# A change to a kernel

A Trainium2 kernel in raw Bass. Each change is traced through the code before it is run; then its result is given, and at the end why.

## The inputs

From the reference program:

~~~python
D_MODEL = 1024
BATCH = 1
SEQ = 512
DEPTH = 1
DEC_BATCH = 8
DEC_SEQ = 1
PAST_LEN = 256
PAGE_SIZE = 128
BRANCH_W = 512
CONV_W = BRANCH_W
CONV_K = 3
SB_HEADS = 8
SB_HEAD_DIM = 64
SB_W = SB_HEADS * SB_HEAD_DIM
SB_BIAS_INIT = -6.0
X_HEADS = 4
X_HEAD_DIM = 128
X_W = X_HEADS * X_HEAD_DIM
N_MEM = 256
N_BRANCH = 3
Q_BLOCK = 128
N_GROUPS = 4
EXPERTS_PER_GROUP = 8
N_EXPERTS = N_GROUPS * EXPERTS_PER_GROUP
TOP_K = 2
D_EXPERT = 512
MOE_BLOCK = 128
EPS = 1e-6
SPLIT_SIZES = (CONV_W, CONV_W, CONV_W, SB_W, SB_W, SB_W, X_W, N_BRANCH * D_MODEL)
SPLIT_POINTS = tuple(int(i) for i in np.cumsum(SPLIT_SIZES)[:-1])
D_IN = sum(SPLIT_SIZES)
kernel_name = 'hybrid_conv_stickbreak_memxattn_hmoe_step'
~~~

The reference program's inputs, by name, type and shape:

~~~text
x_prompt: float32 [1, 512, 1024]
x_sample: float32 [8, 1, 1024]
mem_prompt: float32 [1, 256, 1024]
cache_k: float32 [20, 128, 8, 64]
cache_v: float32 [20, 128, 8, 64]
cache_mem_k: float32 [8, 256, 4, 128]
cache_mem_v: float32 [8, 256, 4, 128]
state_conv: float32 [8, 2, 512]
page_table: int32 [8, 2]
norm1: float32 [1024]
w_in: float32 [1024, 6656]
conv_w: float32 [3, 512]
sb_bias: float32 [8]
mem_norm: float32 [1024]
w_mem_kv: float32 [1024, 1024]
q_norm: float32 [128]
k_norm: float32 [128]
w_branch: float32 [3, 512, 1024]
w_o: float32 [1024, 1024]
norm2: float32 [1024]
w_group: float32 [1024, 4]
b_group: float32 [4]
w_router: float32 [1024, 32]
b_router: float32 [32]
w1: float32 [32, 1024, 512]
w3: float32 [32, 1024, 512]
w2: float32 [32, 512, 1024]
~~~

## The kernel

This version passes the check below. Parts that the changes do not touch are left out, as marked.

~~~python
from contextlib import ExitStack
import concourse.bass as bass
from concourse import mybir
F32 = mybir.dt.float32
F32R = mybir.dt.float32r
I32 = mybir.dt.int32
ALU = mybir.AluOpType
ACT = mybir.ActivationFunctionType
AX = mybir.AxisListType
P = 128
D = 1024
SEQ = 512
NB = 8
TOK = SEQ + NB
NT = SEQ // P + 1
HALF_TOK = TOK // 2
KD = D // P
W = 512
CW = W // P
# ... lines 20 to 23 left out
PAGES = PAST // P
CONV_K = 3
NG, EPG = 4, 8
NE = NG * EPG
NR = NG + NE
DE = 512
# ... lines 30 to 40 left out
CAP = 64
EXTRA = (2 * TOK) // CAP
BLOCKS = NE + EXTRA
SLOTS = BLOCKS * CAP
# ... lines 45 to 47 left out
def build(nc, io):
    ctx = ExitStack()
    with ctx:
# ... lines 51 to 56 left out
        def place(name, region, offset, shape, dt=F32):
            return nc.alloc_sbuf_tensor_at(name, [P] + list(shape), dt, offset=at[region] + offset)
        used = [0]
        def misc(name, shape, dt=F32):
            n = 1
            for s in shape:
                n *= s
            t = place(name, "misc", used[0], shape, dt)
            used[0] += -(-4 * n // 32) * 32
            assert used[0] <= 6144, used
            return t
        def sem(name):
            return ctx.enter_context(nc.semaphore(name))
        ident = misc("ident", [P])
        tri_from = misc("tri_from", [P])
        tri_before = misc("tri_before", [P])
        ones = misc("ones", [P])
# ... lines 74 to 120 left out
        x1 = place("x1", "x", 0, [NT, D])
# ... lines 122 to 150 left out
        w1_sb = [place("w1_a", "t", 0, [KD, DE]), place("w1_b", "ws", 16384, [KD, DE])]
        w3_sb = [place("w3_a", "t", 16384, [KD, DE]), place("w3_b", "qk", 0, [KD, DE])]
        w2_sb = [place("w2_a", "ws", 0, [CW, D]), place("w2_b", "qk", 16384, [CW, D])]
        h_tok = place("h_tok", "ys", 0, [NT, D])
        norm2_bc = place("norm2_bc", "ys", 20480, [D])
        h_t = place("h_t", "xn", 0, [KD, TOK])
# ... lines 157 to 164 left out
        w_r = place("w_r", "t", 53632, [KD, NR])
        route_at = [53632 + 1152]
        def route(name, shape, dt=F32):
            n = 1
            for v in shape:
                n *= v
            t = place(name, "t", route_at[0], shape, dt)
            route_at[0] += -(-4 * n // 32) * 32
            assert route_at[0] <= 61824
            return t
# ... lines 175 to 184 left out
        one1 = route("one1", [NT, EPG])
        one2 = route("one2", [NT, EPG])
        top1 = route("top1", [NT])
        top2 = route("top2", [NT])
        gate1 = route("gate1", [NT])
        gate2 = route("gate2", [NT])
        valid = route("valid", [NT])
        rev = route("rev", [EPG])
        limits = route("limits", [TOK // CAP])
# ... lines 194 to 204 stand in the diff
        extra = misc("extra", [NE])
        extra_end = misc("extra_end", [NE])
        first_slot = misc("first_slot", [NE])
        over_slot = misc("over_slot", [NE])
# ... lines 209 to 225 stand in the diff
        def acc_pair(b):
            return bank(b, 2).rearrange("p (a n) -> p a n", a=2)[:, :, 0:HALF_TOK]
        def halves(tile):
            return tile.rearrange("p (a n) -> p a n", a=2)
        def rows(tt):
            return P if tt < NT - 1 else NB
        def tok(tt):
            return slice(tt * P, tt * P + rows(tt))
        consts = sem("consts")
        norm_ld, small_ld, mem_ld, wmem_ld, state_ld, page_ld = (sem(n) for n in (
            "norm_ld", "small_ld", "mem_ld", "wmem_ld", "state_ld", "page_ld"))
        x_ld = [sem(f"x_ld{t}") for t in range(NT)]
        dve_step, act_step, pool_step = sem("dve_step"), sem("act_step"), sem("pool_step")
        ss_init, sumsq_ok, ms_ok, sqrt_ok, xn_ok = (sem(n) for n in ("ss_init", "sumsq_ok", "ms_ok", "sqrt_ok", "xn_ok"))
        memsq_ok, memn_ok = sem("memsq_ok"), sem("memn_ok")
        MS_MEM, MS_QX, MS_MK = NT + 1, NT + 2, NT + 3
        xt_ps, xt_hi, xt_lo, xst_ps, xst_f, xst_hi, xst_lo = (sem(n) for n in (
            "xt_ps", "xt_hi", "xt_lo", "xst_ps", "xst_f", "xst_hi", "xst_lo"))
        w_ld = [sem(f"w_ld{j}") for j in range(RING)]
        split_hi, split_lo, w_used, pj_sb = (sem(n) for n in ("split_hi", "split_lo", "w_used", "pj_sb"))
        tp_ps, tp_sb = sem("tp_ps"), sem("tp_sb")
        conv_ok, u_ok, qxsq_ok, qxn_ok, qxrs_ok = (sem(n) for n in (
            "conv_ok", "u_ok", "qxsq_ok", "qxn_ok", "qxrs_ok"))
        mk_ok = sem("mk_ok")
        mk_st, kout_st, mid_st, out_st = sem("mk_st"), [sem("kout_st0"), sem("kout_st1")], sem("mid_st"), sem("out_st")
        rows_ok, key_ld = sem("rows_ok"), [sem(f"key_ld{j}") for j in range(KEY_RING)]
        val_ld, val_used = [sem("val_ld0"), sem("val_ld1")], sem("val_used")
        bq_ps, bq_used, dot_ok = sem("bq_ps"), sem("bq_used"), sem("dot_ok")
        cs_ps, cs_mx, cs_exp, cs_nrm, ct_ps, ct_sb, cy_ps, cy_sb = (sem(n) for n in (
            "cs_ps", "cs_mx", "cs_exp", "cs_nrm", "ct_ps", "ct_sb", "cy_ps", "cy_sb"))
        z_ps, z_read, ln_ok, sp_ok, sp_cut, s_ps, t_ok, t_cut, a_ok, y_ps, y_sb = (sem(n) for n in (
            "z_ps", "z_read", "ln_ok", "sp_ok", "sp_cut", "s_ps", "t_ok", "t_cut", "a_ok", "y_ps", "y_sb"))
        zs_ok, zsln_ok, zssp_ok, ss_ps, ts_ok, as_ok, yv_ok = (sem(n) for n in (
            "zs_ok", "zsln_ok", "zssp_ok", "ss_ps", "ts_ok", "as_ok", "yv_ok"))
        zm_ps, zm_mx, pm_exp, pm_ok, pmt_ps, pmt_sb, ym_sb = (sem(n) for n in (
            "zm_ps", "zm_mx", "pm_exp", "pm_ok", "pmt_ps", "pmt_sb", "ym_sb"))
# ... lines 262 to 281 stand in the diff
        def cols(b, first, n):
            return acc_all[:, b * 512 + first:b * 512 + first + n]
        ZM_AT, PMT_AT, YM_AT, SUMS_AT, YV_AT = 0, 256, 320, 0, 384
        def cut(pool, h, tile, ready, fill, done):
            pool.wait_ge(ready, h + 1)
            for kb in range(4):
                v = tile[:, h % 2, SCORE_AT[kb]:SCORE_AT[kb] + P]
                pool.affine_select(out=v, in_=v, compare_op=ALU.is_gt, fill=fill, base=0,
                                   pattern=[[1, P]], channel_multiplier=-1).then_inc(done, 1)
        block = ctx.enter_context(nc.Block())
        @block.sync
        def _(sp):
            for t in START_TILES:
                if t == NT - 1:
                    sp.dma_start(x_in[0:NB, t, :], io["x_sample"].rearrange("b s d -> (b s) d")).then_inc(x_ld[t], 16)
                else:
                    sp.dma_start(x_in[:, t, :], io["x_prompt"].rearrange("b s d -> (b s) d")[tok(t), :]).then_inc(x_ld[t], 16)
# ... lines 299 to 344 left out
            for tt in range(NT):
                sp.wait_ge(tp_sb, JOB_K + tt + 1)
                if tt < NT - 1:
                    sp.dma_start(io["k_p"][tok(tt), :], k_out[:, tt % 2, :]).then_inc(kout_st[tt % 2], 16)
# ... lines 349 to 353 left out
            w1_d = io["w1"].rearrange("e (p k) n -> e p k n", p=P)
            w3_d = io["w3"].rearrange("e (p k) n -> e p k n", p=P)
            w2_d = io["w2"].rearrange("e (p c) n -> e p c n", p=P)
            with sp.Fori(0, 2 * KD // RING) as i:
                for j in range(RING):
                    sp.wait_ge(mg_ok, RING * i + j + 3)
# ... lines 360 to 364 left out
            sp.dma_start(x1[:, 0:NT - 1, :], io["x_prompt"].rearrange("b (t p) d -> p (b t) d", p=P)).then_inc(x1_ld, 16)
            sp.dma_start(x1[0:NB, NT - 1, :], io["x_sample"].rearrange("b s d -> (b s) d")).then_inc(x1_ld, 16)
            for j in range(RING):
                n = 2 * KD + j
                sp.wait_ge(mg_ok, n + 3)
# ... lines 370 to 372 left out
            sp.dma_start(w1_sb[0][:, :, :], w1_d[0]).then_inc(w13_ld[0], 16)
            sp.dma_start(w3_sb[0][:, :, :], w3_d[0]).then_inc(w13_ld[0], 16)
            sp.wait_ge(mg_ok, GATES + 2)
            sp.dma_start(norm2_bc[:, :], io["norm2"].partition_broadcast(P)).then_inc(n2_ld, 16)
            sp.dma_start(w_r[:, :, :], io["router_w"]).then_inc(wr_ld, 16)
            sp.dma_start(w2_sb[0][:, :, :], w2_d[0]).then_inc(w2_ld[0], 16)
            sp.dma_start(w1_sb[1][:, :, :], w1_d[1]).then_inc(w13_ld[1], 16)
            sp.wait_ge(wo_ps, 2 * NT)
            sp.dma_start(w3_sb[1][:, :, :], w3_d[1]).then_inc(w13_ld[1], 16)
            sp.dma_start(w2_sb[1][:, :, :], w2_d[1]).then_inc(w2_ld[1], 16)
            with sp.Fori(0, NE // 2 - 1) as i:
                for j in range(2):
                    sp.wait_ge(up_ps, 2 * i + j + 1)
                    sp.dma_start(w1_sb[j][:, :, :], w1_d[2 * i + 2 + j]).then_inc(w13_ld[j], 16)
                    sp.dma_start(w3_sb[j][:, :, :], w3_d[2 * i + 2 + j]).then_inc(w13_ld[j], 16)
                    sp.wait_ge(y2_ps, 2 * i + j + 1)
# ... lines 389 to 401 stand in the diff
                if tt < NT - 1:
                    sp.dma_start(io["y_p"][tok(tt), :], x1[:, tt, :]).then_inc(out_st, 16)
                else:
                    sp.dma_start(io["y_s"], x1[0:NB, tt, :]).then_inc(out_st, 16)
# ... lines 406 to 410 left out
        def _(pool):
            steps_done = [0]
            def link(ins):
                steps_done[0] += 1
                ins.then_inc(pool_step, 1)
                pool.wait_ge(pool_step, steps_done[0])
            pool.memset(ident[:, :], 0.0).then_inc(pool_step, 1)
            pool.memset(tri_from[:, :], 1.0).then_inc(pool_step, 1)
            pool.memset(tri_before[:, :], 1.0).then_inc(pool_step, 1)
            steps_done[0] += 3
            pool.wait_ge(pool_step, 3)
            pool.affine_select(out=ident[:, :], in_=ident[:, :], compare_op=ALU.not_equal, fill=1.0, base=0,
                               pattern=[[-1, P]], channel_multiplier=1).then_inc(consts, 1)
            pool.affine_select(out=tri_from[:, :], in_=tri_from[:, :], compare_op=ALU.is_ge, fill=0.0, base=0,
                               pattern=[[-1, P]], channel_multiplier=1).then_inc(consts, 1)
            pool.affine_select(out=tri_before[:, :], in_=tri_before[:, :], compare_op=ALU.is_gt, fill=0.0, base=0,
                               pattern=[[1, P]], channel_multiplier=-1).then_inc(consts, 1)
            pool.memset(ones[:, :], 1.0).then_inc(consts, 1)
            pool.dma_start(page_i[:, :], io["page_table"].rearrange("b j -> (b j)").partition_broadcast(P)).then_inc(page_ld, 16)
            pool.iota(row_f[:, :], pattern=[[0, 1]], base=0, channel_multiplier=1,
                      allow_small_or_imprecise_dtypes=True).then_inc(consts, 1)
            pool.wait_ge(rows_ok, 1)
            def load_key(n):
# ... lines 434 to 437 left out
                else:
                    for j in range(PAGES):
                        pool.indirect_dma_start(
                            out=keys[:, slot, j, :], out_offset=None, in_=io["cache_k"],
                            in_offset=bass.IndirectOffsetOnAxis(ap=page_row[:, b * PAGES + j:b * PAGES + j + 1], axis=0),
                        ).then_inc(key_ld[slot], 16)
            def load_val(n):
# ... lines 445 to 450 left out
                else:
                    for j in range(PAGES):
                        pool.indirect_dma_start(
                            out=vals[:, slot, j, :], out_offset=None, in_=io["cache_v"],
                            in_offset=bass.IndirectOffsetOnAxis(ap=page_row[:, b * PAGES + j:b * PAGES + j + 1], axis=0),
# ... lines 456 to 483 left out
            pool.iota(tok_f[:, :], pattern=[[P, NT]], base=0, channel_multiplier=1,
                      allow_small_or_imprecise_dtypes=True).then_inc(pool_step, 1)
            pool.iota(steps[:, :], pattern=[[1, EXTRA]], base=0, channel_multiplier=0,
                      allow_small_or_imprecise_dtypes=True).then_inc(pool_step, 1)
            pool.iota(first_slot[:, :], pattern=[[CAP, NE]], base=0, channel_multiplier=0,
                      allow_small_or_imprecise_dtypes=True).then_inc(pool_step, 1)
            pool.iota(rev[:, :], pattern=[[-1, EPG]], base=EPG, channel_multiplier=0,
# ... lines 491 to 515 stand in the diff
                pool.tensor_copy(slot_now[0:CAP, slot:slot + 1], slot_tok[0:CAP, bass.ds(block, 1)]).then_inc(now_ok, 1)
                pool.wait_ge(now_ok, block + 1)
                pool.sem_inc(carried_pool, 1)
                pool.indirect_dma_start(
                    out=xg[0:CAP, slot, :], out_offset=None, in_=h_dram,
                    in_offset=bass.IndirectOffsetOnAxis(ap=slot_now[0:CAP, slot:slot + 1], axis=0)).then_inc(xg_ld[slot], 16)
            gather(0, 0)
            gather(1, 1)
            with pool.Fori(0, NE // 2 - 1) as i:
                for j in range(2):
                    pool.wait_ge(xgt_ps, 2 * i + j + 1)
                    gather(j, 2 * i + j + 2)
            for j in range(2):
# ... lines 529 to 547 stand in the diff
                return pe.transpose(out, in_, ident[0:k, 0:k])
            pe.wait_ge(consts, 5)
            pe.wait_ge(xn_ok, 1)
            for k in range(KD):
                mm = turn(cols(2, 384 + k * NB, NB), x_in[0:NB, NT - 1, k * P:(k + 1) * P], NB)
# ... lines 553 to 760 left out
            def suffix_sums(h):
# ... lines 762 to 764 left out
                for kb in (0, 1, 3, 2):
                    if kb == 2 and h + 1 < HEADS:
                        pe.wait_ge(z_read, h + 2)
                    mm = pe.matmul(acc_all[:, SUM_AT[kb]:SUM_AT[kb] + SEQ - kb * P], tri_from[:, :],
                                   sp_sb[:, h % 2, SCORE_AT[kb]:SCORE_AT[kb] + SEQ - kb * P], start=True, stop=(kb == 3),
                                   skip_group_check=True)
# ... lines 771 to 799 left out
            for h in range(HEADS):
# ... lines 801 to 815 left out
                if h == 0:
                    pe.wait_ge(zssp_ok, 1)
                    per = NB * HEADS
                    pe.matmul(cols(5, SUMS_AT, per), tri_from[:, :], z_sp[:, 0, :, :], start=True, stop=False,
                              skip_group_check=True)
                    pe.matmul(cols(5, SUMS_AT, per), ones[:, :], z_sp[:, 1, :, :], start=False, stop=True,
                              skip_group_check=True)
                    pe.matmul(cols(5, SUMS_AT + per, per), tri_from[:, :], z_sp[:, 1, :, :], start=True, stop=True,
                              skip_group_check=True).then_inc(ss_ps, 1)
# ... lines 825 to 838 left out
            with pe.Fori(0, KD // RING) as i:
                for j in range(RING):
                    n = 2 * KD + RING * i + j
                    pe.wait_ge(split_lo, IN_CHUNKS + n + 1)
                    pe.wait_ge(gt_sb, n)
                    three_pass(j, acc_pair(0)).then_inc(gt_ps, 1)
                    pe.wait_ge(br_ld[j], 16 * (i + 2 * KD // RING + 1))
# ... lines 846 to 891 stand in the diff
                for k in range(KD):
                    mm = turn(bank(4)[:, k * CAP:(k + 1) * CAP], xg[0:CAP, slot, k:D:KD], CAP)
                mm.then_inc(xgt_ps, 1)
                pe.wait_ge(w13_ld[slot], w13_loads)
                pe.wait_ge(xgt_sb, n + 1)
                for k in range(KD):
                    pe.matmul(bank(5)[0:CAP, :], xg_t[:, slot, k, :], w1_sb[slot][:, k, :], start=(k == 0), stop=(k == KD - 1))
                    mm = pe.matmul(bank(5)[CAP:P, :], xg_t[:, slot, k, :], w3_sb[slot][:, k, :], start=(k == 0),
# ... lines 900 to 905 left out
                pe.wait_ge(w2_ld[slot], w2_loads)
                pe.wait_ge(actt_ok, n + 1)
                pe.wait_ge(y2_sb, n + 1)
                for c in range(CW):
                    pe.matmul(bank(7)[0:CAP, :], act_t[:, slot, c, :], w2_sb[slot][:, c, 0:DE], start=(c == 0),
                              stop=(c == CW - 1))
                    mm = pe.matmul(bank(7)[CAP:P, :], act_t[:, slot, c, :], w2_sb[slot][:, c, DE:D], start=(c == 0),
                                   stop=(c == CW - 1))
                mm.then_inc(y2_ps, 1)
            with pe.Fori(0, NE // 2) as i:
                for j in range(2):
# ... lines 917 to 923 stand in the diff
        def _(act):
            steps_done = [0]
            def link(ins):
                steps_done[0] += 1
                ins.then_inc(act_step, 1)
                act.wait_ge(act_step, steps_done[0])
            act.wait_ge(ss_init, 1)
            act.activation(rs_mem[:, :], ss_mem[:, :], ACT.Sqrt).then_inc(act_step, 1)
            steps_done[0] += 1
# ... lines 933 to 946 left out
            act.sem_inc(pj_sb, 2)
            act.sem_inc(y2_sb, 1)
            for j in range(2):
                act.sem_inc(ydr_st[j], 32)
            def split(slot, loads):
                act.wait_ge(w_ld[slot], loads)
                act.activation(w_hi[:, slot, :, :], w_raw[:, slot, :, :], ACT.Copy).then_inc(split_hi, 1)
            def split_chunk(m):
                split(m % RING, 16 * (m // RING + 1))
            def copy_chunk(m, slot, place):
                act.wait_ge(w_used, m + 1)
                act.activation(halves(place), acc_pair(2 * (slot % 2)), ACT.Copy).then_inc(pj_sb, 1)
            split_chunk(0)
            act.wait_ge(xst_f, 1)
            act.activation(xn_hi[:, :, SEQ:TOK], xst_tmp[:, :, :], ACT.Copy).then_inc(xst_hi, 1)
# ... lines 962 to 1047 left out
            def stick_out(h):
                r, c = HD * (h % 2), h // 2
                act.wait_ge(y_ps, h + 1)
                act.activation(proj[r:r + HD, C0 + c, 0:SEQ], bank(5)[r:r + HD, :], ACT.Copy).then_inc(y_sb, 1)
# ... lines 1052 to 1070 left out
            with act.Fori(0, KD // RING) as i:
                for j in range(RING):
# ... lines 1073 to 1080 left out
                    act.wait_ge(mg_ok, n + 1)
                    act.activation(halves(gate_sb[:, j % 2, :]), acc_pair(0), ACT.Sigmoid).then_inc(gt_sb, 1)
            for tt in range(NT):
                n = rows(tt)
                act.wait_ge(x1_ok, 2 * tt + 2)
                if tt >= 1:
                    act.wait_ge(ss2_ok, tt)
                act.activation(junk2[0:n, :], x1[0:n, tt, :], ACT.Square, accum_out=ss2[0:n, tt:tt + 1]).then_inc(ss2_ok, 1)
                act.wait_ge(ms2_ok, tt + 1)
# ... lines 1090 to 1102 stand in the diff
            act.activation(top2[:, :], top1[:, :], ACT.Exp).then_inc(top_exp, 1)
            def block_act(slot, n, store, stored):
                act.wait_ge(upt_ps, n + 1)
                up = bank(6).rearrange("p (c t) -> p c t", c=CW)
                act.activation(gate_h[:, :, :], up[:, :, 0:CAP], ACT.Sigmoid).then_inc(sig_ok, 1)
                act.wait_ge(y2_ps, n + 1)
                act.wait_ge(ydr_st[slot], stored)
                act.activation(y_out[:, slot, :], bank(7), ACT.Copy).then_inc(y2_sb, 1)
                act.wait_ge(y2_sb, n + 2)
                for half in range(2):
                    act.dma_start(store[:, half * DE:(half + 1) * DE], y_out[half * CAP:(half + 1) * CAP, slot, :]
                                  ).then_inc(ydr_st[slot], 16)
            act.wait_ge(fill_st, 16 * (EXTRA * CAP // SEQ))
            with act.Fori(0, NE // 2) as i:
                for j in range(2):
# ... lines 1118 to 1124 stand in the diff
        def _(dve):
            steps_done = [0]
            def link(ins):
                steps_done[0] += 1
                ins.then_inc(dve_step, 1)
                dve.wait_ge(dve_step, steps_done[0])
            dve.sem_inc(mg_ok, 2)
            dve.memset(ss_mem[:, :], 1.0).then_inc(ss_init, 1)
            def mean_square(i):
# ... lines 1134 to 1136 left out
                dve.tensor_scalar(ss[0:n, t:t + 1], ss[0:n, t:t + 1], 1.0 / D, EPS, ALU.mult, ALU.add).then_inc(ms_ok, 1)
# ... lines 1138 to 1145 left out
            def rest(slot, m):
                dve.wait_ge(split_hi, m + 1)
                dve.tensor_tensor(w_lo[:, slot, :, :], w_raw[:, slot, :, :], w_hi[:, slot, :, :].bitcast(F32),
                                  ALU.subtract).then_inc(split_lo, 1)
# ... lines 1150 to 1153 left out
            dve.tensor_tensor(xst_tmp[:, :, :], cols(2, 384, KD * NB).rearrange("p (k b) -> p k b", k=KD),
                              norm1_t[:, :].unsqueeze(2).to_broadcast([P, KD, NB]), ALU.mult).then_inc(xst_f, 1)
            rest_chunk(0)
            dve.wait_ge(xst_hi, 1)
            dve.tensor_tensor(xn_lo[:, :, SEQ:TOK], xst_tmp[:, :, :], xn_hi[:, :, SEQ:TOK].bitcast(F32),
                              ALU.subtract).then_inc(xst_lo, 1)
            rest_chunk(1)
            for k in range(KD):
                dve.wait_ge(xt_hi, k + 1)
                dve.scalar_tensor_tensor(out=xn_lo[:, k, 0:SEQ], in0=bank(4 + k % 4), scalar=norm1_t[:, k:k + 1],
                                         in1=xn_hi[:, k, 0:SEQ].bitcast(F32), op0=ALU.mult, op1=ALU.subtract).then_inc(xt_lo, 1)
# ... lines 1165 to 1341 left out
            for h in range(HEADS):
# ... lines 1343 to 1350 left out
                if h == 6:
# ... lines 1352 to 1354 left out
                    for r in range(2):
                        pr = slice(r * HD, (r + 1) * HD)
                        last = dve.tensor_copy(proj[pr, C0:C0 + CW, SEQ:TOK], outs[pr, :, :, r])
                    last.then_inc(yv_ok, 1)
# ... lines 1359 to 1361 left out
                if h == 0:
# ... lines 1363 to 1365 left out
                    dve.tensor_tensor(zs_flat, zs_flat, cols(5, SUMS_AT, 2 * per).rearrange("p (j n) -> p j n", j=2), ALU.subtract).then_inc(ts_ok, 1)
            with dve.Fori(0, KD // RING) as i:
                for j in range(RING):
# ... lines 1369 to 1380 left out
                    dve.tensor_tensor(total, total, gate, ALU.add).then_inc(mg_ok, 1)
            dve.wait_ge(x1_ld, 32)
            dve.wait_ge(n2_ld, 16)
            for tt in range(NT):
                n = rows(tt)
                for half in range(2):
                    q = 2 * tt + half
                    dve.wait_ge(wo_ps, q + 1)
                    v = x1[0:n, tt, half * 512:(half + 1) * 512]
                    dve.tensor_tensor(v, v, bank(q % 4)[0:n, :], ALU.add).then_inc(x1_ok, 1)
                dve.wait_ge(ss2_ok, tt + 1)
                dve.tensor_scalar(rs2[0:n, tt:tt + 1], ss2[0:n, tt:tt + 1], 1.0 / D, EPS, ALU.mult, ALU.add).then_inc(ms2_ok, 1)
                dve.wait_ge(rt2_ok, tt + 1)
                link(dve.reciprocal(rs2[0:n, tt:tt + 1], rs2[0:n, tt:tt + 1]))
                dve.scalar_tensor_tensor(out=h_tok[0:n, tt, :], in0=x1[0:n, tt, :], scalar=rs2[0:n, tt:tt + 1],
                                         in1=norm2_bc[0:n, :], op0=ALU.mult, op1=ALU.mult).then_inc(h_ok, 1)
# ... lines 1397 to 1402 stand in the diff
            link(dve.tensor_tensor(logits[:, 0:NT - 1, :], lg[:, 0:NT - 1, :], bc(rbias_bc[:, :].unsqueeze(1), [P, NT - 1, NR]), ALU.add))
            link(dve.tensor_tensor(logits[0:NB, NT - 1, :], lg[0:NB, NT - 1, :], rbias_bc[0:NB, :], ALU.add))
            link(dve.tensor_reduce(g_top[:, :], logits[:, :, 0:NG], AX.X, ALU.max))
            dve.tensor_tensor(g_tmp[:, :, :], logits[:, :, 0:NG], bc(g_top[:, :].unsqueeze(2), [P, NT, NG]),
                              ALU.subtract).then_inc(lg_max, 1)
            def first_best(one, values, best, tmp, n):
                link(dve.tensor_tensor(tmp, values, bc(best.unsqueeze(2), [P, NT, n]), ALU.is_equal))
                link(dve.tensor_tensor(tmp, tmp, bc(rev[:, EPG - n:EPG].unsqueeze(1), [P, NT, n]), ALU.mult))
                link(dve.tensor_reduce(best, tmp, AX.X, ALU.max))
                link(dve.tensor_tensor(one, tmp, bc(best.unsqueeze(2), [P, NT, n]), ALU.is_equal))
            dve.wait_ge(lg_exp, 1)
# ... lines 1414 to 1417 left out
            for tt in range(NT):
                last = dve.tensor_tensor(e_all[:, tt, :, :], logits[:, tt, NG:NR].rearrange("p (g x) -> p g x", g=NG),
# ... lines 1420 to 1425 left out
            link(dve.scalar_tensor_tensor(out=e_in[:, :, :], in0=one1[:, :, :], scalar=-1e30, in1=e_in[:, :, :],
                                          op0=ALU.mult, op1=ALU.add))
            link(dve.tensor_reduce(top2[:, :], e_in[:, :, :], AX.X, ALU.max))
            link(dve.tensor_tensor(top1[:, :], top2[:, :], gate1[:, :], ALU.subtract))
            first_best(one2[:, :, :], e_in[:, :, :], top2[:, :], e_tmp[:, :, :], EPG)
            dve.sem_inc(top_ok, 1)
            for pick, one in ((pick1, one1), (pick2, one2)):
                for tt in range(NT):
                    last = dve.tensor_tensor(pick[:, tt, :, :], bc(g_one[:, tt, :].unsqueeze(2), [P, NG, EPG]),
# ... lines 1435 to 1441 stand in the diff
            link(dve.reciprocal(gate1[:, :], gate1[:, :]))
# ... lines 1443 to 1449 stand in the diff
            link(dve.tensor_tensor(low_part[:, :, :], low_tri[:, :, :], bc(extra[:, :].unsqueeze(1), [P, NE, NE]), ALU.mult))
            link(dve.tensor_reduce(over_slot[:, :], low_part[:, :, :], AX.X, ALU.add))
            link(dve.tensor_tensor(extra_end[:, :], over_slot[:, :], extra[:, :], ALU.add))
            link(dve.tensor_scalar(over_slot[:, :], over_slot[:, :], float(CAP), float((NE - 1) * CAP), ALU.mult, ALU.add))
            link(dve.tensor_tensor(over_slot[:, :], over_slot[:, :], first_slot[:, :], ALU.subtract))
            rank = bank(1)[:, 0:NT * NE].rearrange("p (t e) -> p t e", t=NT)
            link(dve.tensor_tensor(dest[:, :, :], rank, bc(first_slot[:, :].unsqueeze(1), [P, NT, NE]), ALU.add))
# ... lines 1457 to 1467 stand in the diff
            link(dve.tensor_scalar(over_cnt[:, :], over_cnt[:, :], float(NE - 1), None, ALU.min))
            link(dve.tensor_copy(over_i[:, 0:EXTRA], over_cnt[:, :]))
            dve.tensor_copy(over_i[:, EXTRA:EXTRA + 1], extra_end[:, NE - 1:NE]).then_inc(over_ok, 1)
            dve.wait_ge(ids_ps, 1)
            dve.tensor_copy(slot_tok[0:CAP, :], bank(3)[0:CAP, 0:BLOCKS]).then_inc(ids_ok, 1)
            def block_dve(slot, n):
                dve.wait_ge(xgt_ps, n + 1)
# ... lines 1475 to 1479 left out
                dve.tensor_tensor(gate_h[:, :, :], gate_h[:, :, :], up[:, :, 0:CAP], ALU.mult).then_inc(half_ok, 1)
                dve.wait_ge(half_ok, n + 1)
                dve.tensor_tensor(act_t[:, slot, :, :], gate_h[:, :, :], up[:, :, CAP:P], ALU.mult).then_inc(actt_ok, 1)
            with dve.Fori(0, NE // 2) as i:
                for j in range(2):
# ... lines 1485 to 1499 stand in the diff
    "cache_mem_k": None, "cache_mem_v": None, "state_conv": None, "page_table": None, "norm1": None, "w_in": None,
    "conv_w": None, "sb_bias": None, "mem_norm": None, "w_mem_kv": None, "q_norm": None, "k_norm": None,
    "w_branch": None, "w_o": None, "norm2": None, "router_w": None, "router_b": None, "w1": None, "w3": None, "w2": None,
}
OUTS = (
    ("y_p", (1, SEQ, D)), ("y_s", (NB, 1, D)), ("k_p", (1, SEQ, HEADS, HD)), ("v_p", (1, SEQ, HEADS, HD)),
# ... lines 1506 to 1513 left out
def kernel(**inputs):
# ... lines 1515 to 1535 left out
    for name in INS:
        v = np.ascontiguousarray(a[name])
        arrays["in_" + name] = v
        io[name] = nc.dram_tensor("in_" + name, v.shape, mybir.dt.from_np(v.dtype), kind="ExternalInput").ap()
    for name, shape in OUTS:
        io[name] = nc.dram_tensor("out_" + name, shape, F32, kind="ExternalOutput").ap().rearrange(FLAT[name])
# ... lines 1542 to 1544 left out
~~~

## The check

Each version is built for the chip and then run in the instruction-level simulator with its race detector on. The run must end, and the outputs must be finite and agree with the reference within bounds. A version can fail by a data race, a semaphore race, a deadlock, NaN or inf, wrong values, a read of memory that it has not written, or a refusal by the build. The simulator fills memory that was never written with NaN and refuses most reads of bytes that still belong to an earlier tile.

## Change 1, to the kernel above

~~~diff
--- before.py
+++ after.py
@@ -194,11 +194,14 @@
         over_part = route("over_part", [NE, TOK // CAP])
         pick1 = route("pick1", [NT, NG, EPG])
         pick2 = route("pick2", [NT, NG, EPG])
-        picked = route("picked", [NT, NE])
+        picked = route("picked", [NT + 1, NE])
+        block_at = place("block_at", "t", 52352, [BLOCKS + 1])
+        pos_at = place("pos_at", "t", 52576, [CAP])
+        place_in = place("place_in", "t", 52832, [2 * NT])
         dest = route("dest", [NT, NE])
         over = route("over", [NT, NE])
-        dest1 = route("dest1", [NT])
-        dest2 = route("dest2", [NT])
+        dests = place("dests", "t", 52896, [2 * NT])
+        dest1, dest2 = dests[:, 0:NT], dests[:, NT:2 * NT]
         dest1_i = misc("dest1_i", [NT], I32)
         dest2_i = misc("dest2_i", [NT], I32)
         count = misc("count", [NE])
@@ -209,17 +212,18 @@
         steps = misc("steps", [EXTRA])
         tok_f = misc("tok_f", [NT])
         over_who = place("over_who", "t", 32768, [EXTRA, NE])
-        zero_row = place("zero_row", "t", 34816, [NE])
+        logits_t = place("logits_t", "t", 32768, [TOK])
+        from_block = place("from_block", "t", 34880, [2 * NT, BLOCKS + 1])
+        at_pos = place("at_pos", "t", 36992, [2 * NT, CAP])
+        in_block = place("in_block", "t", 39552, [2 * NT, BLOCKS])
         over_cnt = misc("over_cnt", [EXTRA])
         over_i = misc("over_i", [EXTRA + 1], I32)
-        slot_rows = misc("slot_rows", [CAP])
         slot_tok = misc("slot_tok", [BLOCKS], I32)
         slot_now = misc("slot_now", [2], I32)
-        ya = place("ya", "t", 0, [2, D])
-        yb = place("yb", "t", 8192, [2, D])
+        ya = place("ya", "t", 0, [NT, D])
+        yb = place("yb", "t", 20480, [NT, D])
         h_dram = nc.dram_tensor("h_dram", [TOK, D], F32, kind="Internal").ap()
         y_dram = nc.dram_tensor("y_dram", [SLOTS, D], F32, kind="Internal").ap()
-        slot_dram = nc.dram_tensor("slot_dram", [SLOTS, 1], F32, kind="Internal").ap()
         acc_all = ctx.enter_context(nc.psum_tensor("acc_all", [P, 8 * 512], F32))
         def bank(b, n=1):
             return acc_all[:, b * 512:(b + n) * 512]
@@ -262,20 +266,20 @@
         br_ld = [sem(f"br_ld{j}") for j in range(RING)]
         gt_ps, gt_sb, br_ps, term_ok, mg_ok = (sem(n) for n in ("gt_ps", "gt_sb", "br_ps", "term_ok", "mg_ok"))
         GATES, MID_STORES = 3 * KD, 16 * 10
-        POOL_CONSTS = 3 + 7 + 2
+        POOL_CONSTS = 3 + 9 + 2
         fill_st = sem("fill_st")
         carried_pe, carried_pool = sem("carried_pe"), sem("carried_pool")
         wo_ld, x1_ld, n2_ld, wr_ld, wo_ps, x1_ok = (sem(n) for n in ("wo_ld", "x1_ld", "n2_ld", "wr_ld", "wo_ps", "x1_ok"))
         ss2_ok, ms2_ok, rt2_ok, h_ok, ht_ps, ht_sb, h_st = (sem(n) for n in (
             "ss2_ok", "ms2_ok", "rt2_ok", "h_ok", "ht_ps", "ht_sb", "h_st"))
-        lg_ps, lg_max, lg_exp, top_ok, top_exp, pick_ok, rank_ps, dest_ok, ids_st, ids_ld, ids_ps, ids_ok, over_ok = (
-            sem(n) for n in ("lg_ps", "lg_max", "lg_exp", "top_ok", "top_exp", "pick_ok", "rank_ps", "dest_ok",
-                             "ids_st", "ids_ld", "ids_ps", "ids_ok", "over_ok"))
+        lgt_ps, lgt_sb, lg_ps, lg_max, lg_exp, top_ok, top_exp, pick_ok, rank_ps, dest_ok, ids_ps, ids_ok, over_ok = (
+            sem(n) for n in ("lgt_ps", "lgt_sb", "lg_ps", "lg_max", "lg_exp", "top_ok", "top_exp", "pick_ok", "rank_ps",
+                             "dest_ok", "ids_ps", "ids_ok", "over_ok"))
         w13_ld, w2_ld = [sem("w13_ld0"), sem("w13_ld1")], [sem("w2_ld0"), sem("w2_ld1")]
         now_ok, xgt_ps, xgt_sb, up_ps, up_ok, upt_ps, sig_ok, half_ok, actt_ok, y2_ps, y2_sb = (sem(n) for n in (
             "now_ok", "xgt_ps", "xgt_sb", "up_ps", "up_ok", "upt_ps", "sig_ok", "half_ok", "actt_ok", "y2_ps", "y2_sb"))
         xg_ld = [sem("xg_ld0"), sem("xg_ld1")]
-        ydr_st, ys_ld, y_done = [sem("ydr_st0"), sem("ydr_st1")], [sem("ys_ld0"), sem("ys_ld1")], sem("y_done")
+        ydr_st, ys_ld, y_done = [sem("ydr_st0"), sem("ydr_st1")], [sem(f"ys_ld{t}") for t in range(NT)], sem("y_done")
         (JOB_QSS, JOB_MT, JOB_V, JOB_STATE, JOB_MP, JOB_Q, JOB_QX, JOB_K, JOB_U, JOB_MK, JOBS) = (
             0, 1, 5, 10, 11, 15, 16, 17, 22, 23, 25)
         START_TILES = (NT - 1, 0, 1, 2, 3)
@@ -389,13 +393,14 @@
                     sp.dma_start(w2_sb[j][:, :, :], w2_d[2 * i + 2 + j]).then_inc(w2_ld[j], 16)
             sp.wait_ge(over_ok, 1)
             n_extra = sp.value_load(over_i[0:1, EXTRA:EXTRA + 1], min_val=0, max_val=EXTRA)
-            with sp.Fori(0, EXTRA) as i:
-                with sp.If(n_extra > i):
-                    e = sp.value_load(over_i[0:1, bass.ds(i, 1)], min_val=0, max_val=NE - 1)
-                    sp.wait_ge(y2_ps, NE + i)
-                    sp.dma_start(w1_sb[0][:, :, :], w1_d[e]).then_inc(w13_ld[0], 16)
-                    sp.dma_start(w3_sb[0][:, :, :], w3_d[e]).then_inc(w13_ld[0], 16)
-                    sp.dma_start(w2_sb[0][:, :, :], w2_d[e]).then_inc(w2_ld[0], 16)
+            with sp.If(n_extra > 0):
+                with sp.Fori(0, EXTRA) as i:
+                    with sp.If(n_extra > i):
+                        e = sp.value_load(over_i[0:1, bass.ds(i, 1)], min_val=0, max_val=NE - 1)
+                        sp.wait_ge(y2_ps, NE + i)
+                        sp.dma_start(w1_sb[0][:, :, :], w1_d[e]).then_inc(w13_ld[0], 16)
+                        sp.dma_start(w3_sb[0][:, :, :], w3_d[e]).then_inc(w13_ld[0], 16)
+                        sp.dma_start(w2_sb[0][:, :, :], w2_d[e]).then_inc(w2_ld[0], 16)
             sp.wait_ge(mid_st, MID_STORES)
             for tt in range(NT):
                 sp.wait_ge(y_done, tt + 1)
@@ -491,25 +496,18 @@
                       allow_small_or_imprecise_dtypes=True).then_inc(pool_step, 1)
             pool.iota(limits[:, :], pattern=[[CAP, TOK // CAP]], base=CAP, channel_multiplier=0,
                       allow_small_or_imprecise_dtypes=True).then_inc(pool_step, 1)
+            pool.iota(block_at[:, :], pattern=[[CAP, BLOCKS + 1]], base=0, channel_multiplier=0,
+                      allow_small_or_imprecise_dtypes=True).then_inc(pool_step, 1)
+            pool.iota(pos_at[:, :], pattern=[[1, CAP]], base=-CAP, channel_multiplier=0,
+                      allow_small_or_imprecise_dtypes=True).then_inc(pool_step, 1)
             pool.memset(low_tri[:, :, :], 1.0).then_inc(pool_step, 1)
             pool.memset(valid[:, :], 1.0).then_inc(pool_step, 1)
-            steps_done[0] += 7
+            steps_done[0] += 9
             pool.wait_ge(pool_step, steps_done[0])
             link(pool.affine_select(out=low_tri[:, :, :], in_=low_tri[:, :, :], compare_op=ALU.is_gt, fill=0.0, base=0,
                                     pattern=[[1, NE], [-1, NE]], channel_multiplier=0))
             link(pool.affine_select(out=valid[:, NT - 1:NT], in_=valid[:, NT - 1:NT], compare_op=ALU.is_gt, fill=0.0,
                                     base=NB, pattern=[[0, 1]], channel_multiplier=-1))
-            link(pool.memset(zero_row[:, :], 0.0))
-            pool.dma_start(slot_dram.rearrange("(p n) o -> p (n o)", p=P), zero_row[:, 0:SLOTS // P]).then_inc(ids_st, 16)
-            pool.wait_ge(ids_st, 16)
-            pool.wait_ge(dest_ok, 1)
-            for tt in range(NT):
-                for d in (dest1_i, dest2_i):
-                    pool.indirect_dma_start(
-                        out=slot_dram, out_offset=bass.IndirectOffsetOnAxis(ap=d[0:rows(tt), tt:tt + 1], axis=0),
-                        in_=tok_f[0:rows(tt), tt:tt + 1], in_offset=None).then_inc(ids_st, 16)
-            pool.wait_ge(ids_st, 16 * (2 * NT + 1))
-            pool.dma_start(slot_rows[0:BLOCKS, :], slot_dram.rearrange("(b n) o -> b (n o)", b=BLOCKS)).then_inc(ids_ld, 16)
             pool.wait_ge(ids_ok, 1)
             pool.wait_ge(h_st, 16 * NT)
             def gather(slot, block):
@@ -529,19 +527,18 @@
                 pool.wait_ge(ydr_st[j], 32 * (NE // 2 + 1))
             pool.wait_ge(over_ok, 1)
             n_extra = pool.value_load(over_i[0:1, EXTRA:EXTRA + 1], min_val=0, max_val=EXTRA)
-            with pool.Fori(0, EXTRA) as i:
-                with pool.If(n_extra > i):
-                    pool.wait_ge(xgt_ps, NE + i)
-                    gather(0, NE + i)
-                    pool.wait_ge(ydr_st[0], 32 * (NE // 2 + 2) + 32 * i)
+            with pool.If(n_extra > 0):
+                with pool.Fori(0, EXTRA) as i:
+                    with pool.If(n_extra > i):
+                        pool.wait_ge(xgt_ps, NE + i)
+                        gather(0, NE + i)
+                        pool.wait_ge(ydr_st[0], 32 * (NE // 2 + 2) + 32 * i)
             for n in range(2 * NT):
                 tt, which = divmod(n, 2)
-                if tt >= 2:
-                    pool.wait_ge(y_done, tt - 1)
                 buf, d = ((ya, dest1_i), (yb, dest2_i))[which]
                 pool.indirect_dma_start(
-                    out=buf[0:rows(tt), tt % 2, :], out_offset=None, in_=y_dram,
-                    in_offset=bass.IndirectOffsetOnAxis(ap=d[0:rows(tt), tt:tt + 1], axis=0)).then_inc(ys_ld[tt % 2], 16)
+                    out=buf[0:rows(tt), tt, :], out_offset=None, in_=y_dram,
+                    in_offset=bass.IndirectOffsetOnAxis(ap=d[0:rows(tt), tt:tt + 1], axis=0)).then_inc(ys_ld[tt], 16)
         @block.tensor
         def _(pe):
             def turn(out, in_, k):
@@ -846,46 +843,62 @@
                     pe.wait_ge(term_ok, n - KD)
                     branch(j, 2, acc_pair(2)).then_inc(br_ps, 1)
             pe.wait_ge(wo_ld, 16)
-            for n in range(2 * NT):
+            def merge_out(n):
                 tt, half = divmod(n, 2)
-                if n == 0:
-                    pe.wait_ge(mg_ok, GATES + 2)
                 if n >= 4:
                     pe.wait_ge(x1_ok, n - 3)
                 for k in range(KD):
                     mm = pe.matmul(bank(n % 4)[0:rows(tt), :], merged[:, k, tok(tt)], w_o[:, k, half * 512:(half + 1) * 512],
                                    start=(k == 0), stop=(k == KD - 1))
                 mm.then_inc(wo_ps, 1)
-            for tt in range(NT):
+            def turn_h(tt):
                 pe.wait_ge(h_ok, tt + 1)
                 for q in range(2):
                     n = 2 * tt + q
-                    if n >= 4:
-                        pe.wait_ge(ht_sb, n - 3)
+                    if n >= 2:
+                        pe.wait_ge(ht_sb, n - 1)
                     for kk in range(4):
                         k = 4 * q + kk
-                        mm = turn(bank(4 + n % 4)[:, kk * rows(tt):(kk + 1) * rows(tt)],
+                        mm = turn(bank(4 + n % 2)[:, kk * rows(tt):(kk + 1) * rows(tt)],
                                   h_tok[0:rows(tt), tt, k * P:(k + 1) * P], rows(tt))
                     mm.then_inc(ht_ps, 1)
-            pe.wait_ge(wr_ld, 16)
+            def route_h(tt):
+                pe.wait_ge(ht_sb, 2 * tt + 2)
+                out = bank(6)[0:NR, tok(tt)] if tt < NT - 1 else bank(7)[0:NR, 0:NB]
+                for k in range(KD):
+                    mm = pe.matmul(out, w_r[:, k, :], h_t[:, k, tok(tt)], start=(k == 0), stop=(k == KD - 1))
+                return mm
+            pe.wait_ge(mg_ok, GATES + 2)
+            for tt in range(NT):
+                merge_out(2 * tt)
+                merge_out(2 * tt + 1)
+                if tt == 0:
+                    pe.wait_ge(wr_ld, 16)
+                else:
+                    turn_h(tt - 1)
+                if tt >= 2:
+                    route_h(tt - 2)
+            route_h(NT - 2)
+            turn_h(NT - 1)
+            route_h(NT - 1).then_inc(lgt_ps, 1)
+            pe.wait_ge(lgt_sb, 2)
             pe.wait_ge(x1_ok, 2 * NT)
-            pe.wait_ge(ht_sb, 2 * NT)
             for tt in range(NT):
-                for k in range(KD):
-                    mm = pe.matmul(bank(0)[0:rows(tt), tt * NR:(tt + 1) * NR], h_t[:, k, tok(tt)], w_r[:, k, :],
-                                   start=(k == 0), stop=(k == KD - 1))
+                mm = turn(bank(0)[0:rows(tt), tt * NR:(tt + 1) * NR], logits_t[0:NR, tok(tt)], NR)
             mm.then_inc(lg_ps, 1)
             pe.wait_ge(pick_ok, 1)
-            for tt in range(NT):
-                o = bank(1)[:, tt * NE:(tt + 1) * NE]
-                pe.matmul(o, tri_before[:, :], picked[:, tt, :], start=True, stop=(tt == 0))
-                for earlier in range(tt):
-                    pe.matmul(o, ones[:, :], picked[:, earlier, :], start=False, stop=(earlier == tt - 1))
-            for tt in range(NT):
-                mm = pe.matmul(bank(2)[:, 0:NE], ones[:, :], picked[:, tt, :], start=(tt == 0), stop=(tt == NT - 1))
+            o = bank(1)[:, 0:(NT + 1) * NE]
+            pe.matmul(o, tri_before[:, :], picked[:, :, :], start=True, stop=False, skip_group_check=True)
+            for back in range(1, NT + 1):
+                mm = pe.matmul(o[:, back * NE:], ones[:, :], picked[:, 0:NT + 1 - back, :], start=False, stop=(back == NT),
+                               skip_group_check=True)
             mm.then_inc(rank_ps, 1)
-            pe.wait_ge(ids_ld, 16)
-            turn(bank(3)[0:CAP, 0:BLOCKS], slot_rows[0:BLOCKS, :], BLOCKS).then_inc(ids_ps, 1)
+            pe.wait_ge(dest_ok, 1)
+            for q in range(2 * NT):
+                n = rows(q % NT)
+                mm = pe.matmul(bank(3)[0:CAP, 0:BLOCKS], at_pos[0:n, q, :], in_block[0:n, q, :], start=(q == 0),
+                               stop=(q == 2 * NT - 1))
+            mm.then_inc(ids_ps, 1)
             def expert(slot, n, w13_loads, w2_loads, xg_loads):
                 pe.wait_ge(xg_ld[slot], xg_loads)
                 pe.sem_inc(carried_pe, 1)
@@ -917,7 +930,8 @@
                     expert(j, 2 * i + j, 32 * i + 32, 16 * i + 16, 16 * i + 16)
             pe.wait_ge(over_ok, 1)
             n_extra = pe.value_load(over_i[0:1, EXTRA:EXTRA + 1], min_val=0, max_val=EXTRA)
-            with pe.Fori(0, EXTRA) as i:
+            with pe.If(n_extra > 0):
+              with pe.Fori(0, EXTRA) as i:
                 with pe.If(n_extra > i):
                     expert(0, NE + i, 16 * NE + 32 * i + 32, 8 * NE + 16 * i + 16, 8 * NE + 16 * i + 16)
         @block.scalar
@@ -1090,13 +1104,14 @@
                 act.activation(rs2[0:n, tt:tt + 1], rs2[0:n, tt:tt + 1], ACT.Sqrt).then_inc(rt2_ok, 1)
                 act.wait_ge(h_ok, tt + 1)
                 act.dma_start(h_dram[tok(tt), :], h_tok[0:n, tt, :]).then_inc(h_st, 16)
-            for tt in range(NT):
-                n = rows(tt)
                 for q in range(2):
                     m = 2 * tt + q
                     act.wait_ge(ht_ps, m + 1)
                     act.activation(h_t[:, 4 * q:4 * q + 4, tok(tt)],
-                                   bank(4 + m % 4)[:, 0:4 * n].rearrange("p (k n) -> p k n", k=4), ACT.Copy).then_inc(ht_sb, 1)
+                                   bank(4 + m % 2)[:, 0:4 * n].rearrange("p (k n) -> p k n", k=4), ACT.Copy).then_inc(ht_sb, 1)
+            act.wait_ge(lgt_ps, 1)
+            act.activation(logits_t[0:NR, 0:SEQ], bank(6)[0:NR, :], ACT.Copy).then_inc(lgt_sb, 1)
+            act.activation(logits_t[0:NR, SEQ:TOK], bank(7)[0:NR, 0:NB], ACT.Copy).then_inc(lgt_sb, 1)
             act.wait_ge(lg_max, 1)
             act.activation(g_exp[:, :, :], g_tmp[:, :, :], ACT.Exp).then_inc(lg_exp, 1)
             act.wait_ge(top_ok, 1)
@@ -1118,7 +1133,8 @@
                     block_act(j, 2 * i + j, y_dram[bass.ds((2 * i + j) * CAP, CAP), :], 32 * i + 32)
             act.wait_ge(over_ok, 1)
             n_extra = act.value_load(over_i[0:1, EXTRA:EXTRA + 1], min_val=0, max_val=EXTRA)
-            with act.Fori(0, EXTRA) as i:
+            with act.If(n_extra > 0):
+              with act.Fori(0, EXTRA) as i:
                 with act.If(n_extra > i):
                     block_act(0, NE + i, y_dram[bass.ds((NE + i) * CAP, CAP), :], 32 * (NE // 2 + 1) + 32 * i)
         @block.vector
@@ -1397,6 +1413,7 @@
             def bc(v, shape):
                 return v.to_broadcast(shape)
             link(dve.memset(logits[:, :, :], 0.0))
+            link(dve.memset(picked[:, NT:NT + 1, :], 0.0))
             dve.wait_ge(lg_ps, 1)
             dve.wait_ge(pool_step, POOL_CONSTS)
             lg = bank(0)[:, 0:NT * NR].rearrange("p (t r) -> p t r", t=NT)
@@ -1435,7 +1452,7 @@
                                              bc(one[:, tt, :].unsqueeze(1), [P, NG, EPG]), ALU.mult)
             link(last)
             experts = "p t g x -> p t (g x)"
-            dve.tensor_tensor(picked[:, :, :], pick1[:, :, :, :].rearrange(experts), pick2[:, :, :, :].rearrange(experts),
+            dve.tensor_tensor(picked[:, 0:NT, :], pick1[:, :, :, :].rearrange(experts), pick2[:, :, :, :].rearrange(experts),
                               ALU.add).then_inc(pick_ok, 1)
             dve.wait_ge(top_exp, 1)
             link(dve.tensor_scalar(gate1[:, :], top2[:, :], 1.0, None, ALU.add))
@@ -1443,7 +1460,7 @@
             link(dve.tensor_tensor(gate1[:, :], gate1[:, :], g_prob[:, :], ALU.mult))
             link(dve.tensor_tensor(gate2[:, :], gate1[:, :], top2[:, :], ALU.mult))
             dve.wait_ge(rank_ps, 1)
-            link(dve.tensor_copy(count[:, :], bank(2)[:, 0:NE]))
+            link(dve.tensor_copy(count[:, :], bank(1)[:, NT * NE:(NT + 1) * NE]))
             link(dve.tensor_tensor(over_part[:, :, :], bc(count[:, :].unsqueeze(2), [P, NE, TOK // CAP]),
                                    bc(limits[:, :].unsqueeze(1), [P, NE, TOK // CAP]), ALU.is_gt))
             link(dve.tensor_reduce(extra[:, :], over_part[:, :, :], AX.X, ALU.add))
@@ -1457,11 +1474,24 @@
             link(dve.tensor_scalar(over[:, :, :], rank, float(CAP), None, ALU.is_ge))
             link(dve.tensor_tensor(over[:, :, :], over[:, :, :], bc(over_slot[:, :].unsqueeze(1), [P, NT, NE]), ALU.mult))
             link(dve.tensor_tensor(dest[:, :, :], dest[:, :, :], over[:, :, :], ALU.add))
-            for pick, d, d_i in ((pick1, dest1, dest1_i), (pick2, dest2, dest2_i)):
+            for pick, d in ((pick1, dest1), (pick2, dest2)):
                 link(dve.tensor_tensor(over[:, :, :], dest[:, :, :], pick[:, :, :, :].rearrange(experts), ALU.mult))
-                link(dve.tensor_reduce(d[:, :], over[:, :, :], AX.X, ALU.add))
-                link(dve.tensor_copy(d_i[:, :], d[:, :]))
-            dve.sem_inc(dest_ok, 1)
+                link(dve.tensor_reduce(d, over[:, :, :], AX.X, ALU.add))
+            q_n = 2 * NT
+            link(dve.tensor_tensor(from_block[:, :, :], bc(dests[:, :].unsqueeze(2), [P, q_n, BLOCKS + 1]),
+                                   bc(block_at[:, :].unsqueeze(1), [P, q_n, BLOCKS + 1]), ALU.is_ge))
+            link(dve.tensor_reduce(place_in[:, :], from_block[:, :, :], AX.X, ALU.add))
+            link(dve.tensor_tensor(in_block[:, :, :], from_block[:, :, 0:BLOCKS], from_block[:, :, 1:BLOCKS + 1], ALU.subtract))
+            for which in range(2):
+                v = in_block[:, which * NT:(which + 1) * NT, :]
+                last = dve.tensor_tensor(v, v, bc(tok_f[:, :].unsqueeze(2), [P, NT, BLOCKS]), ALU.mult)
+            link(last)
+            link(dve.scalar_tensor_tensor(out=place_in[:, :], in0=place_in[:, :], scalar=-float(CAP), in1=dests[:, :],
+                                          op0=ALU.mult, op1=ALU.add))
+            dve.tensor_tensor(at_pos[:, :, :], bc(place_in[:, :].unsqueeze(2), [P, q_n, CAP]),
+                              bc(pos_at[:, :].unsqueeze(1), [P, q_n, CAP]), ALU.is_equal).then_inc(dest_ok, 1)
+            link(dve.tensor_copy(dest1_i[:, :], dest1))
+            link(dve.tensor_copy(dest2_i[:, :], dest2))
             link(dve.tensor_tensor(over_who[:, :, :], bc(steps[:, :].unsqueeze(2), [P, EXTRA, NE]),
                                    bc(extra_end[:, :].unsqueeze(1), [P, EXTRA, NE]), ALU.is_ge))
             link(dve.tensor_reduce(over_cnt[:, :], over_who[:, :, :], AX.X, ALU.add))
@@ -1485,15 +1515,16 @@
                     block_dve(j, 2 * i + j)
             dve.wait_ge(over_ok, 1)
             n_extra = dve.value_load(over_i[0:1, EXTRA:EXTRA + 1], min_val=0, max_val=EXTRA)
-            with dve.Fori(0, EXTRA) as i:
+            with dve.If(n_extra > 0):
+              with dve.Fori(0, EXTRA) as i:
                 with dve.If(n_extra > i):
                     block_dve(0, NE + i)
             for tt in range(NT):
                 n = rows(tt)
-                dve.wait_ge(ys_ld[tt % 2], 32 * (tt // 2 + 1))
-                link(dve.scalar_tensor_tensor(out=x1[0:n, tt, :], in0=ya[0:n, tt % 2, :], scalar=gate1[0:n, tt:tt + 1],
+                dve.wait_ge(ys_ld[tt], 32)
+                link(dve.scalar_tensor_tensor(out=x1[0:n, tt, :], in0=ya[0:n, tt, :], scalar=gate1[0:n, tt:tt + 1],
                                               in1=x1[0:n, tt, :], op0=ALU.mult, op1=ALU.add))
-                dve.scalar_tensor_tensor(out=x1[0:n, tt, :], in0=yb[0:n, tt % 2, :], scalar=gate2[0:n, tt:tt + 1],
+                dve.scalar_tensor_tensor(out=x1[0:n, tt, :], in0=yb[0:n, tt, :], scalar=gate2[0:n, tt:tt + 1],
                                          in1=x1[0:n, tt, :], op0=ALU.mult, op1=ALU.add).then_inc(y_done, 1)
 INS = {
     "x_prompt": (1, SEQ, D), "x_sample": (NB, 1, D), "mem_prompt": (1, NM, D), "cache_k": None, "cache_v": None,
~~~

### Trace

1. The diff, in order.
- Tiles: `picked` becomes [6, 32]. `block_at`, `pos_at`, `place_in` and `dests` go at t+52352 to 52936. `logits_t`, `from_block`, `at_pos` and `in_block` go at t+32768 to 41472. `zero_row`, `slot_rows` and `slot_dram` go. `ya` and `yb` grow to five tiles.
- Semaphores: `POOL_CONSTS` becomes 14. `lgt_ps` and `lgt_sb` are new, `ids_st` and `ids_ld` go, and `ys_ld` has five.
- SP, Pool, PE, ACT and DVE: `If(n_extra > 0)` wraps the extra-block loops.
- Pool: two more iotas; the DRAM scatter goes; the last gathers no longer wait on `y_done`.
- PE: output projection, transposes and router are interleaved on banks 0-3, 4-5 and 6-7; the rank uses bank 1; slot ids come from a matmul into bank 3.
- ACT: h_t copies move into the tile loop, and two `logits_t` copies are added.
- DVE: the one-hot slot arithmetic and per-tile final waits.

2. Bytes. TOK=520, EXTRA=16, BLOCKS=48. `block_at` takes 196: 52352-52548. `pos_at` takes 256: 52576-52832. `place_in` takes 40: to 52872. `dests` takes 40: 52896-52936. `w_r` starts at 53632. `logits_t` takes 2080: to 34848. `from_block` takes 1960: 34880-36840. `at_pos` takes 2560: 36992-39552. `in_block` takes 1920: to 41472. None of the new names overlap one another. `over_who` (32768-34816) lies on `logits_t`, but DVE writes it after `wait_ge(lg_ps, 1)`, when PE has read `logits_t`. The route area grows by 128 and loses 64; the left-out route lines prevent a total against 61824.

3. Pool constants. Three initial increments, then tok_f, steps, first_slot, rev, limits, block_at, pos_at, low_tri, valid: nine, then two links. That is 14, equal to `3 + 9 + 2`. The dropped `zero_row` link was beyond the count DVE waits for. DVE waits 14 before using `block_at`.

4. Does the early iota at t+52352 hit live data? The wait ahead of it is in left-out lines, and so is the placement of `merged`. `merged` is read by PE until the output projection ends. The printed lines place nothing else on 52352-52936. This stays open as a risk and is not a finding.

5. Can the new PE order deadlock? tt=0: `merge_out(0)`, `(1)`, then `wr_ld`, whose DMA SP issues after `mg_ok` GATES+2. tt=1: `merge_out(2)`, `(3)`, then `turn_h(0)` waits h_ok 1. DVE needs wo_ps 2, ss2_ok 1 and rt2_ok 1, all available. ACT, after h_ok 1, waits ht_ps 1 and 2, which `turn_h(0)` gives without a wait. tt=2: `merge_out(4)` waits x1_ok 1 and `(5)` waits 2; `turn_h(1)` waits h_ok 2, for which wo_ps 4 is already given, and ACT reaches tile 1 after ht_ps 2. Its n=2 waits ht_sb 1 and n=3 waits 2. `route_h(0)` waits ht_sb 2. tt=4: `merge_out(8)`, `(9)` wait x1_ok 5 and 6, `turn_h(3)` h_ok 4, `route_h(2)` ht_sb 6. The tail has `route_h(3)` at ht_sb 8, `turn_h(4)` at h_ok 5, and `route_h(4)` at ht_sb 10. No cycle.

6. PSUM in that stretch. Banks 4 and 5 alternate: n=2 rewrites bank 4 after ht_sb 1, the copy of n=0. Bank 6 holds four sequential groups on columns 0-511, each closed before the next. The Trainium skill's PSUM page says `first_mm` clears bits over the bank and not data, so finished columns survive. Tile 4 uses bank 7. ACT reads 6 and 7 only after `lgt_ps`, attached to the last matmul; the skill's TensorE page has matmuls completing in program order. Expert matmuls into 6 and 7 come after `lgt_sb` 2. Closed.

7. Does h_t get written too early? ACT now copies h_t tile 0 while later projection matmuls read `merged` and `w_o`. h_t is xn+0 to 16640. The placements of `merged`, `w_o` and `junk2` are left out. SP holds the `qk` expert loads until `wo_ps` 2*NT, but that does not prove where `w_o` lies. No printed line shows an overlap.

8. Logits. `route_h` gives [36, n] with w_r stationary; `turn` with ident[0:36, 0:36] gives [n, 36] at column tt*36 of bank 0. PE waits lgt_sb 2 and x1_ok 10, so bank 0 is free and both copies are complete. Last tile fills rows 0-7, the rows DVE reads. Shapes agree.

9. Rank. The first matmul covers 192 columns with start. For back=1 the output columns 32-191 take picked 0-4; back=3 adds picked 0-2 to columns 96-191; back=5 adds picked 0 to columns 160-191. Tile tt gets its own triangular part plus all earlier tiles; tile 5 gets triangular times zero plus all five, the count. `picked[:, NT]` is zeroed by a linked memset before `pick_ok`. Every later column has its bit set by the first matmul, so it adds. All stay in one bank, one group, with group checks off. DVE reads count from columns 160-191: correct.

10. Slot ids. For dest=130, from_block is 1 at b=0,1,2; the sum is 3; in_block is 1 only at b=2; place_in = 130-192 = -62. `pos_at` runs -64 to -1, so index 2 matches, and 130-128 is 2. For the highest slot 3071, the entry b=48 (3072) is 0, so in_block index 47 is 1. The matmul sums token id into (position, block), over q=0-4 for dest1 and 5-9 for dest2, with n=8 at q=4 and 9. Unused slots get 0, the old zero fill. Operands [n,64] and [n,48] give [64,48] in bank 3, read by DVE for x1 before x1_ok 10. Sums contain at most one non-zero term per used slot, so ids are preserved.

11. Are the DVE steps ordered? from_block, sum and difference are linked. The two tok_f products are disjoint and the second is linked; the first precedes it on the FIFO engine, and one more linked instruction follows before `dest_ok`. PE waits `dest_ok`. Integer `dest1_i` and `dest2_i` come later, but both are linked before `over_ok`, which Pool waits on before the final gathers. Expert tiles that may lie on at_pos are filled after `ids_ok`, hence after PE has read it.

12. Final gathers. `ya` covers 0-20480 and `yb` 20480-40960, over w1_a, w3_a and scratch. Pool first waits both `ydr_st` at 32*17=544: initial 32 plus 16 blocks of 32. Each store follows y2_ps, so weight reads are over; extra blocks are waited inside their loop. The removed `y_done` waits guarded two-deep reuse, and now each tile has its own slot. Each `ys_ld[tt]` gets 16+16=32, matching the wait, with no mixing between tiles.

13. Is the removed scatter needed anywhere? `ids_st` and `ids_ld` had waits only in Pool and PE, and both go. The outer `If` reads the same `n_extra` on all five engines; for zero, no extra block ran before either. For positive counts the inner loops are unchanged. The two-space indents nest consistently.

14. Weighing. No certain fault is found. The riskiest new access is the early Pool iota at t+52352, with the h_t copies next; their closing waits and placements are among left-out lines, and a failure there would be a data race. For visible accesses, the widest is yb over scratch, closed by the `ydr_st` waits. The forecast is a pass, with that reservation.

Verdict before the run: it passes the check (chance of passing: 66 in 100).

### Result

The version passed the check.

## Why change 1 passed

A near version failed with a semaphore race:

~~~text
SemaphoreRace: DVE (I-5956) waits for semaphore $250 ys_ld0 >= 32, which can be met by Pool (I-941) (incremented it to 16), Pool (I-944) (incremented it to 32) and also by Pool (I-965) (incremented it to 80), Pool (I-968) (incremented it to 96): on hardware the wait may pass after either.
~~~

From that version to this one:

~~~diff
--- before.py
+++ after.py
@@ -280,5 +280,5 @@
             "now_ok", "xgt_ps", "xgt_sb", "up_ps", "up_ok", "upt_ps", "sig_ok", "half_ok", "actt_ok", "y2_ps", "y2_sb"))
         xg_ld = [sem("xg_ld0"), sem("xg_ld1")]
-        ydr_st, ys_ld, y_done = [sem("ydr_st0"), sem("ydr_st1")], [sem("ys_ld0"), sem("ys_ld1")], sem("y_done")
+        ydr_st, ys_ld, y_done = [sem("ydr_st0"), sem("ydr_st1")], [sem(f"ys_ld{t}") for t in range(NT)], sem("y_done")
         (JOB_QSS, JOB_MT, JOB_V, JOB_STATE, JOB_MP, JOB_Q, JOB_QX, JOB_K, JOB_U, JOB_MK, JOBS) = (
             0, 1, 5, 10, 11, 15, 16, 17, 22, 23, 25)
@@ -539,5 +539,5 @@
                 pool.indirect_dma_start(
                     out=buf[0:rows(tt), tt, :], out_offset=None, in_=y_dram,
-                    in_offset=bass.IndirectOffsetOnAxis(ap=d[0:rows(tt), tt:tt + 1], axis=0)).then_inc(ys_ld[tt % 2], 16)
+                    in_offset=bass.IndirectOffsetOnAxis(ap=d[0:rows(tt), tt:tt + 1], axis=0)).then_inc(ys_ld[tt], 16)
         @block.tensor
         def _(pe):
@@ -1522,5 +1522,5 @@
             for tt in range(NT):
                 n = rows(tt)
-                dve.wait_ge(ys_ld[tt % 2], 32 * (tt // 2 + 1))
+                dve.wait_ge(ys_ld[tt], 32)
                 link(dve.scalar_tensor_tensor(out=x1[0:n, tt, :], in0=ya[0:n, tt, :], scalar=gate1[0:n, tt:tt + 1],
                                               in1=x1[0:n, tt, :], op0=ALU.mult, op1=ALU.add))
~~~

The place most easily broken is the final gather. The change drops Pool's `pool.wait_ge(y_done, tt - 1)`, so all ten indirect DMAs may be in flight together. Two things keep that right: each tile has its own rows in `ya` and `yb` (`buf[0:rows(tt), tt, :]`), and each tile has its own semaphore, `.then_inc(ys_ld[tt], 16)` against `dve.wait_ge(ys_ld[tt], 32)`. Only that tile's two gathers can supply the 32.

The near version had the separate rows but kept `ys_ld[tt % 2]`. Tiles 0, 2 and 4 then shared `ys_ld0`, 32 each, 96 in all. DVE's wait for 32 was meant for tile 0's two gathers (16, 32), but the message shows that Pool increments reaching 80 and 96, which the totals place at tile 4, could meet it too. The earlier kernel shared the semaphores safely, because the wait on `y_done` held tile 2's gathers until DVE had finished tile 0.

The deciding rule is in the Trainium skill's DMA page: DMAs finish independently on up to 16 engines, so two in flight on one semaphore can fill each other's count; it asks for one semaphore per in-flight slot. The message reports increments that are ordered neither after the wait nor after the increments that it counted.

The trace in hindsight. The forecast was right. Step 12 decided it: "Each `ys_ld[tt]` gets 16+16=32, matching the wait, with no mixing between tiles". It paired the removed `y_done` waits only with buffer reuse and did not say that they had also kept shared counts apart. Step 14 ranked the iota at t+52352 as riskiest instead.

Steps 4 and 7 rested on left-out placements and waits, and step 2 on left-out route lines; the pass settles these as far as the check goes. Behaviour on the chip was not run.

To carry over. When a change removes the consumer-to-producer wait between DMA rounds, check both the buffer slots and the semaphores: a transfer that may now be in flight for a different wait needs its own semaphore, even if the buffers no longer overlap, unless its increments are ordered after the earlier wait or after the increments that this wait counted.
